# A change to a kernel

A Trainium2 kernel in raw Bass. Each change is traced through the code before it is run; then its result is given, and at the end why.

## The inputs

From the reference program:

~~~python
D_MODEL = 1024
BATCH = 1
SEQ = 256
DEPTH = 1
DEC_BATCH = 1
DEC_SEQ = 1024
PAST_LEN = 128
D_A = 1024
A_CHUNK = 128
A_GROUPS = 8
A_GROUP_DIM = D_A // A_GROUPS
D_B = 1024
B_HEAD_DIM = 128
B_HEADS = D_B // B_HEAD_DIM
B_CHUNK = 16
N_EXPERTS = 16
EXPERT_FF = 1024
CAPACITY_FACTOR = 2
EPS = 1e-6
SPLIT_SIZES = (D_A, D_A, D_B, D_B, D_B, D_B, D_B, D_MODEL, D_MODEL)
D_IN = 2 * D_A + 5 * D_B + 2 * D_MODEL
kernel_name = "hybrid_gmlp_hgrn2_ec_encoder"
_drawn_inputs = setup_inputs
def setup_inputs(seed: int = 0) -> dict:
    key = jax.random.key(seed)
    ks = jax.random.split(key, 20)
    f32 = jnp.float32
    def nrm(k, shape, scale):
        return jax.random.normal(k, shape, f32) * scale
    return {
        'x_prompt': nrm(ks[0], (BATCH, SEQ, D_MODEL), 1.0),
        'x_sample': nrm(ks[1], (DEC_BATCH, DEC_SEQ, D_MODEL), 1.0),
        'norm1_g': 1.0 + nrm(ks[2], (DEPTH, D_MODEL), 0.02),
        'w_in': nrm(ks[3], (DEPTH, D_MODEL, D_IN), D_MODEL ** -0.5),
        'a_vnorm_g': 1.0 + nrm(ks[4], (DEPTH, D_A), 0.02),
        'a_spatial_w': nrm(ks[5], (DEPTH, A_GROUPS, A_CHUNK, A_CHUNK), A_CHUNK ** -0.5),
        'a_spatial_b': 1.0 + nrm(ks[6], (DEPTH, A_GROUPS, A_CHUNK), 0.02),
        'b_lb_logits': 1.0 + nrm(ks[7], (2, DEPTH, D_B), 0.1),
        'b_onorm_g': 1.0 + nrm(ks[8], (DEPTH, B_HEAD_DIM), 0.02),
        'w_branch_a': nrm(ks[9], (DEPTH, D_A, D_MODEL), D_A ** -0.5),
        'w_branch_b': nrm(ks[10], (DEPTH, D_B, D_MODEL), D_B ** -0.5),
        'w_out': nrm(ks[11], (DEPTH, D_MODEL, D_MODEL), D_MODEL ** -0.5),
        'norm2_g': 1.0 + nrm(ks[12], (DEPTH, D_MODEL), 0.02),
        'w_router': nrm(ks[13], (DEPTH, D_MODEL, N_EXPERTS), D_MODEL ** -0.5),
        'w_exp_gate': nrm(ks[14], (DEPTH, N_EXPERTS, D_MODEL, EXPERT_FF), D_MODEL ** -0.5),
        'w_exp_up': nrm(ks[15], (DEPTH, N_EXPERTS, D_MODEL, EXPERT_FF), D_MODEL ** -0.5),
        'w_exp_down': nrm(ks[16], (DEPTH, N_EXPERTS, EXPERT_FF, D_MODEL), EXPERT_FF ** -0.5),
        'final_g': 1.0 + nrm(ks[17], (D_MODEL,), 0.02),
    }
def setup_inputs(seed=0):
    import zlib
    import numpy as np
    out = dict(_drawn_inputs(seed))
    spreads = {}
    factors = {'a_vnorm_g': 5.754,
     'a_spatial_b': 5.931,
     'b_onorm_g': 4.906,
     'norm2_g': 3.549,
     'final_g': 2.871}
    for name, (base, spread) in spreads.items():
        noise = np.random.default_rng([zlib.crc32(name.encode()), seed]).standard_normal(out[name].shape)
        drawn = base * np.exp(spread * noise) if base else spread * noise
        out[name] = __import__('jax').numpy.asarray(drawn.astype(out[name].dtype))
    for name, factor in factors.items():
        out[name] = (out[name] * factor).astype(out[name].dtype)
    return out
~~~

## The kernel

This version passes the check below. Parts that the changes do not touch are left out, as marked.

~~~python
from contextlib import ExitStack
import concourse.bass as bass
from concourse import mybir
F32 = mybir.dt.float32
F32R = mybir.dt.float32r
U32 = mybir.dt.uint32
I32 = mybir.dt.int32
U8 = mybir.dt.uint8
ALU = mybir.AluOpType
ACT = mybir.ActivationFunctionType
AX = mybir.AxisListType
P = 128
D = 1024
KC = D // P
T_PROMPT = 256
T_SAMPLE = 1024
T = T_PROMPT + T_SAMPLE
NT = T // P
# ... lines 19 to 21 left out
NE = 16
CAP_S = 2 * T_SAMPLE // NE
CAP_P = 2 * T_PROMPT // NE
SLOTS = CAP_S + CAP_P
EPS = 1e-6
PART = 320
PARTS = T // PART
LEVELS = 7
CREDIT = 8
COL_U, COL_V, COL_Q, COL_I, COL_ZF, COL_ZB, COL_GO, COL_GA, COL_GB = (j * D for j in range(9))
SEQS = ((0, NT_PROMPT), (NT_PROMPT, NT))
def cols(w, c0):
    return w.rearrange("(k p) n -> p k n", p=P)[:, :, bass.ds(c0, P)]
class Stage:
# ... lines 36 to 47 left out
    def sb(self, name, shape, dt=F32):
        return self.ctx.enter_context(self.nc.sbuf_tensor(f"{self.name}_{name}", shape, dt))
# ... lines 50 to 54 left out
    def stand(self, eng):
        self.waited = self.waited or self.sem("waited")
        eng.sem_inc(self.waited, 1)
    def block(self):
        return self.nc.Block()
class WeightStream:
    def __init__(self, st, per):
        self.st, self.per = st, per
# ... lines 63 to 76 left out
    def load(self, sp, r, t, src):
# ... lines 78 to 80 left out
        self.st.stand(sp)
# ... lines 82 to 94 left out
    def multiply(self, nc, pe, r, t, part, x_hi, x_lo):
# ... lines 96 to 100 left out
        out, c = self.out[b][:, 0:PART], slice(part * PART, (part + 1) * PART)
        for k in range(KC):
            nc.tensor.matmul(out, self.hi[s][:, k, :], x_hi[:, k, c], start=(k == 0), stop=False)
            nc.tensor.matmul(out, self.hi[s][:, k, :], x_lo[:, k, c], start=False, stop=False)
            mm = nc.tensor.matmul(out, self.lo[s][:, k, :], x_hi[:, k, c], start=False, stop=(k == KC - 1))
        mm.then_inc(self.group_done, 1)
# ... lines 107 to 113 left out
    def pe_credit(self, pe):
        pe.sem_inc(self.group_done, PARTS * CREDIT)
    def act_credit(self, act):
        act.sem_inc(self.hi_ready, CREDIT)
        for b in range(2):
            act.sem_inc(self.bank_free[b], CREDIT)
    def pool_credit(self, pool):
        pool.sem_inc(self.lo_ready, CREDIT)
def norm_in(nc, C, x_prompt, x_sample, norm1_g, h_hi, h_lo):
    PAIRS = NT // 2
    with Stage(nc, "n1") as st:
# ... lines 125 to 133 left out
        with st.block() as block:
# ... lines 135 to 161 left out
            def _(dve):
                def scale(t):
                    dve.wait_ge(ssq_ready, t + 1)
                    nc.vector.tensor_scalar(var[:, t:t + 1], ssq[:, t:t + 1], 1.0 / D, EPS, ALU.mult,
                                            ALU.add).then_inc(var_ready, 1)
# ... lines 167 to 171 left out
                    nc.vector.scalar_tensor_tensor(out=xn[:, t % 2, :], in0=x[:, t, :], scalar=rstd[:, t:t + 1],
                                                   in1=gain[:], op0=ALU.mult, op1=ALU.mult).then_inc(xn_ready, 1)
                dve.wait_ge(gain_loaded, 16)
                scale(0)
                for t in range(NT):
# ... lines 177 to 179 left out
                    c = slice(t * P, (t + 1) * P)
# ... lines 181 to 183 left out
            def _(pe):
                for t in range(NT):
# ... lines 186 to 188 left out
                    for k in range(KC):
                        mm = nc.tensor.transpose(xT[:, t % 2, k, :], xn[:, t % 2, k * P:(k + 1) * P], C.ident[:])
                    mm.then_inc(xT_ready, 1)
def constants(nc, C, st, b_lb_logits, b_onorm_g, a_vnorm_g):
    C.ident = st.sb("ident", [P, P])
    C.ones = st.sb("ones", [P, P])
    C.eps = st.sb("eps", [P, 1])
    C.mask = st.sb("mask", [P, LEVELS + 1, P], U8)
    C.lb = st.sb("lb", [P, 2, HEADS])
    C.one_minus_lb = st.sb("one_minus_lb", [P, 2, HEADS])
    C.onorm = st.sb("onorm", [P, 1])
    C.vnorm = st.sb("vnorm", [P, GROUPS])
    with Stage(nc, "const") as s:
        logits = s.sb("logits", [P, 2, HEADS])
        top, expo, prob = (s.sb(n, [P, 2, HEADS]) for n in ("top", "expo", "prob"))
        same = s.sb("same", [P, LEVELS + 1, P])
        diff = s.sb("diff", [P, LEVELS + 1, P])
        cut = s.sb("cut", [P, LEVELS + 1, P])
        loaded, filled, half, made, lb_step = (s.sem(n) for n in ("loaded", "filled", "half", "made", "lb_step"))
        expo_ready = s.sem("expo_ready")
        with s.block() as block:
# ... lines 210 to 216 left out
            def _(pool):
# ... lines 218 to 221 left out
                for l in range(LEVELS):
# ... lines 223 to 225 left out
                    nc.gpsimd.affine_select(out=blocks, in_=ones, compare_op=ALU.is_ge, fill=0.0, base=0,
                                            pattern=[[-b, P // b], [0, b]], channel_multiplier=1).then_inc(half, 1)
                pool.wait_ge(half, LEVELS)
                for l in range(LEVELS):
# ... lines 230 to 232 left out
                    nc.gpsimd.affine_select(out=ones, in_=blocks, compare_op=ALU.is_ge, fill=0.0, base=b - 1,
                                            pattern=[[b, P // b], [0, b]], channel_multiplier=-1).then_inc(made, 1)
            @block.vector
            def _(dve):
                dve.wait_ge(made, LEVELS)
                nc.vector.tensor_copy(C.ident[:], same[:, 0, :])
                nc.vector.tensor_copy(C.mask[:, 0, :], same[:, 0, :])
                nc.vector.tensor_tensor(diff[:, 1:, :], same[:, 1:, :], same[:, 0:LEVELS, :], ALU.subtract).then_inc(lb_step, 1)
# ... lines 241 to 249 left out
                nc.vector.tensor_tensor(prob[:], expo[:], top[:], ALU.mult).then_inc(lb_step, 1)
                dve.wait_ge(lb_step, 5)
                nc.vector.tensor_tensor(C.lb[:], prob[:], prob[:], ALU.subtract).then_inc(lb_step, 1)
                dve.wait_ge(lb_step, 6)
                nc.vector.tensor_scalar(C.one_minus_lb[:], C.lb[:], -1.0, 1.0, ALU.mult, ALU.add)
            @block.scalar
            def _(act):
                act.wait_ge(lb_step, 3)
# ... lines 258 to 263 stand in the diff
    order = (COL_I, COL_Q, COL_ZF, COL_ZB, COL_GO)
# ... lines 265 to 283 stand in the diff
        DIAG, KTF, KTB, STATE, OUT, ONES = 0, 8, 9, 10, 11, 12
        NQ = 2 * (LEVELS + 1)
        NY = 3
        state_f = [c for a, z in SEQS for c in range(a, z - 1)]
        state_b = [c for a, z in SEQS for c in range(z - 1, a, -1)]
        firsts_f, firsts_b = [a for a, _ in SEQS], [z - 1 for _, z in SEQS]
        after = {j: [j] for j in range(STEPS)}
        def sp_round(sp, r):
            for t, c in enumerate(order):
                W.load(sp, r, t, cols(w_in, c + r * P))
        def store(sp, g):
            sp.wait_ge(s["y_ready"], NY * (g + 1) + CREDIT)
            st.stand(sp)
            sp.dma_start(yb_dram[bass.ds(g * P, P), :], y[:]).then_inc(s["y_stored"], 16)
        def act_buffers(act, r, t):
            if t == TI:
                act.wait_ge(s["v_step"], r + CREDIT)
            if t == TQ:
                act.wait_ge(s["gla_step"], STEPS * (r - 1) + DIAG + 1 + 2 * STEPS)
                act.wait_ge(s["Q_ready"], NQ * (r - 1) + 2 + 2 * NQ)
            if t == TZF:
                act.wait_ge(s["gla_step"], STEPS * (r - 1) + KTF + 1 + 2 * STEPS)
                act.wait_ge(s["Q_ready"], NQ * (r - 1) + 4 + 2 * NQ)
# ... lines 307 to 313 stand in the diff
            out, free = W.result(act, r, t, part)
            c = slice(part * PART, (part + 1) * PART)
            if t == TI:
                nc.scalar.activation(vT[:, c], out, ACT.Copy).then_inc(free, 1)
            elif t == TQ:
                nc.scalar.activation(q[:, c], out, ACT.Copy).then_inc(free, 1)
            elif t in (TZF, TZB):
                f, k = ((f_f, k_f), (f_b, k_b))[t == TZB]
                nc.scalar.activation(f[:, c], out, ACT.Sigmoid)
                nc.scalar.activation(k[:, c], out, ACT.Sigmoid, scale=-1.0).then_inc(free, 1)
# ... lines 324 to 335 stand in the diff
                out, free = W.result(dve, r, TGO, part)
                c = slice(part * PART, (part + 1) * PART)
                nc.vector.tensor_tensor(so[:, c], out, so[:, c], ALU.mult).then_inc(free, 1)
        def pe_values(pe, r):
            for b in range(2):
                pe.wait_ge(W.bank_free[b], PARTS // 2 * (W.per * r + TI + 1) + CREDIT)
            pe.wait_ge(s["y_ready"], NY * r + CREDIT)
            for c in range(NT):
                mm = nc.tensor.transpose(bank_cols(0, c), vT[:, c * P:(c + 1) * P], C.ident[:])
            mm.then_inc(s["v_step"], 1)
        def act_values(act, r):
            act.wait_ge(s["v_step"], r + 1 + CREDIT)
            act.wait_ge(s["gla_step"], STEPS * (r - 1) + OUT + 1 + 2 * STEPS)
            nc.scalar.activation(v[:].rearrange("p (c t) -> p c t", t=P), Gc[:, 0:NT, :], ACT.Copy).then_inc(s["v_ready"], 1)
        def gla_at(g, step):
            return STEPS * g + step + 1 + 2 * STEPS
        def pe_step(pe, g, j):
            base = 3 * (j % 2)
            if j == DIAG:
                pe.wait_ge(s["v_ready"], g + 1)
                pe.wait_ge(s["k_sum_ready"], g + 1)
                for c in range(NT):
                    t = slice(c * P, (c + 1) * P)
                    mm = nc.tensor.matmul(bank_cols(0, c), k_sum[:, t], q[:, t], start=True, stop=True)
            elif j <= LEVELS:
# ... lines 361 to 382 stand in the diff
                    t = slice(c * P, (c + 1) * P)
                    mm = nc.tensor.matmul(Gc[:, n, :], Kt[:, t], v[:, t], start=True, stop=True)
            elif j == OUT:
                pe.wait_ge(s["S_ready"], 16 * (g + 1))
                pe.wait_ge(s["A_merged"], 8 * g + 8)
                pe.wait_ge(s["Q_ready"], NQ * g + NQ + 2 * NQ)
                for c in range(NT):
                    t = slice(c * P, (c + 1) * P)
                    terms = [(v[:, t], A[:, t])]
                    if c not in firsts_f:
                        terms.append((S_f[:, c, :], Q_f[:, t]))
                    if c not in firsts_b:
                        terms.append((S_b[:, c, :], Q_b[:, t]))
                    for n, (lhs, rhs) in enumerate(terms):
                        mm = nc.tensor.matmul(bank_cols(0, c), lhs, rhs, start=(n == 0), stop=(n == len(terms) - 1))
            else:
                pe.wait_ge(s["sq_ready"], g + 1)
                for a in range(0, T, 512):
                    z = min(a + 512, T)
                    mm = nc.tensor.matmul(G[:, 3 + a // 512, :, :].rearrange("p c t -> p (c t)")[:, 0:z - a],
                                          C.ones[:], sq[:, a:z], start=True, stop=True)
            mm.then_inc(s["gla_step"], 1)
# ... lines 405 to 411 left out
                        for j in after[n]:
                            pe_step(pe, g, j)
            if project:
                pe_values(pe, r)
        def act_gla(act, g, j):
            if j in (KTF, KTB):
# ... lines 418 to 423 stand in the diff
                act.wait_ge(s["gla_step"], gla_at(g, OUT))
                nc.scalar.activation(sq[:].rearrange("p (c t) -> p c t", t=P), Gc[:, 0:NT, :],
                                     ACT.Square).then_inc(s["sq_ready"], 1)
            elif j == ONES:
                act.wait_ge(s["gla_step"], gla_at(g, ONES))
                nc.scalar.activation(rt[:].rearrange("p (c t) -> p c t", t=P), Gc[:, 12:12 + NT, :], ACT.Sqrt,
# ... lines 430 to 440 left out
                        act_move(act, r, t, part)
                    if gla:
                        for j in after.get(PARTS * t + part, ()):
                            act_gla(act, g, j)
            if project:
                act_values(act, r)
# ... lines 447 to 455 stand in the diff
                if not gla:
                    continue
# ... lines 458 to 472 stand in the diff
        def total_of(F, tot, l):
            return F[:] if l == 0 else tot[:, tot_at[l - 1]:tot_at[l]]
# ... lines 475 to 481 stand in the diff
            dve.wait_ge(s["rt_ready"], g + CREDIT)
            nc.vector.tensor_tensor(Q_f[:], q[:], f_f[:], ALU.mult).then_inc(s["Q_ready"], 1)
            nc.vector.tensor_tensor(Q_b[:], q[:], f_b[:], ALU.mult).then_inc(s["Q_ready"], 1)
            for l in range(1, LEVELS + 1):
                if l >= 2:
                    dve.wait_ge(s["tot_ready"], 2 * (LEVELS * g + l - 1))
                for F, tot in ((f_f, tot_f), (f_b, tot_b)):
                    two = level_total(F, tot, l)
                    nc.vector.tensor_tensor(total_of(F, tot, l), two[:, :, 0], two[:, :, 1], ALU.mult).then_inc(s["tot_ready"], 1)
        def dve_merge(dve, g, j):
            if j == DIAG:
                dve.wait_ge(s["A_clear"], 1)
            else:
                dve.wait_ge(s["A_merged"], 8 * g + j)
            dve.wait_ge(s["gla_step"], gla_at(g, j))
            st.stand(dve)
            for out, c0, c1 in spans(3 * (j % 2)):
                n = c1 - c0
                cp = nc.vector.copy_predicated(A[:, c0 * P:c1 * P].rearrange("p (c t) -> p c t", t=P),
                                               C.mask[:, j, :].unsqueeze(1).broadcast_to([P, n, P]), out)
# ... lines 502 to 507 stand in the diff
                half = pairs(Q[:], b)[:, :, side, :]
                nc.vector.tensor_tensor(half, half, over(total[:, :, 1 - side], b), ALU.mult).then_inc(s["Q_ready"], 1)
        def dve_states(dve, g):
            dve.wait_ge(s["gla_step"], gla_at(g, STATE))
            totf, totb = total_of(f_f, tot_f, LEVELS), total_of(f_b, tot_b, LEVELS)
            runs = [(n, c, c + 1, S_f, totf, c in firsts_f) for n, c in enumerate(state_f)]
            runs += [(n + len(state_f), c, c - 1, S_b, totb, c in firsts_b) for n, c in enumerate(state_b)]
            half = len(state_f)
            for i in range(half):
                for n, c, to, S, tot, first in (runs[i], runs[i + half]):
                    done = 2 * i + (S is S_b)
                    if not first:
                        dve.wait_ge(s["S_ready"], 16 * g + done - 1)
                    if first:
                        nc.vector.tensor_copy(S[:, to, :], Gc[:, n, :]).then_inc(s["S_ready"], 1)
                    else:
                        nc.vector.scalar_tensor_tensor(out=S[:, to, :], in0=S[:, c, :], scalar=tot[:, c:c + 1],
                                                       in1=Gc[:, n, :], op0=ALU.mult, op1=ALU.add).then_inc(s["S_ready"], 1)
        def dve_output(dve, g):
# ... lines 527 to 533 stand in the diff
            dve.wait_ge(s["y_ready"], NY * g + 2 + CREDIT)
            nc.vector.tensor_tensor(y3, Gc[:, 0:NT, :], y3, ALU.mult).then_inc(s["y_ready"], 1)
        def dve_round(dve, r, g, project, gla):
# ... lines 537 to 545 stand in the diff
                dve_project(dve, r)
                dve_output_gate(dve, r)
        with st.block() as block:
            @block.sync
            def _(sp):
                sp.sem_inc(s["y_stored"], 16 * CREDIT)
                sp_round(sp, 0)
# ... lines 553 to 556 left out
                sp.wait_ge(s["y_stored"], 16 * (HEADS + CREDIT))
            @block.scalar
            def _(act):
                W.act_credit(act)
                act.sem_inc(s["rt_ready"], CREDIT)
                act_round(act, 0, None, True, False)
                with act.Fori(0, HEADS - 1) as g:
                    act_round(act, g + 1, g, True, True)
                act_round(act, None, HEADS - 1, False, True)
# ... lines 566 to 572 stand in the diff
                    pool_round(pool, g + 1, g, True, True)
                pool_round(pool, None, HEADS - 1, False, True)
            @block.tensor
            def _(pe):
                W.pe_credit(pe)
                pe.sem_inc(s["gla_step"], 2 * STEPS)
                pe.sem_inc(s["v_step"], CREDIT)
# ... lines 580 to 584 left out
            def _(dve):
                dve.sem_inc(s["Q_ready"], 2 * NQ)
                dve.sem_inc(s["y_ready"], CREDIT)
# ... lines 588 to 593 left out
def gmlp(nc, C, w_in, w_s, b_s, h_hi, h_lo, ya_dram):
    PER, ROUNDS = 2, GROUPS // 2
    with Stage(nc, "gm") as st:
        W = WeightStream(st, PER)
        v = st.sb("v", [P, GROUPS, T])
        act_out = [st.sb(f"act_out{t}", [P, T]) for t in range(PER)]
        vn = [st.sb(f"vn{t}", [P, T]) for t in range(PER)]
        ya = [st.sb(f"ya{t}", [P, T]) for t in range(PER)]
        sq = ya
# ... lines 603 to 607 left out
        G = st.ps("G", [P, 6, 4, P])
# ... lines 609 to 617 left out
        def pe_turn_v(pe, r, t):
# ... lines 619 to 622 left out
            for c in range(NT):
                mm = nc.tensor.transpose(out[:, c, :], act_out[t][:, c * P:(c + 1) * P], C.ident[:])
            mm.then_inc(s["v_turned"], 1)
# ... lines 626 to 641 left out
        def dve_v_round(dve, r):
            for t in range(PER):
# ... lines 644 to 646 left out
                nc.vector.tensor_copy(chunks(v[:, bass.ds(n, 1), :].rearrange("p a t -> p (a t)")), out).then_inc(s["v_copied"], 1)
                dve.wait_ge(s["v_squared"], n + 1)
                nc.vector.tensor_reduce(ssq[:, bass.ds(n, 1), :].rearrange("p a c -> p (a c)"), chunks(sq[t][:]),
                                        AX.X, ALU.add).then_inc(s["v_summed"], 1)
        def pool_v_round(pool, r):
            for t in range(PER):
# ... lines 653 to 656 left out
                src = v[:, bass.ds(n, 1), :].rearrange("p a t -> p (a t)")
                nc.gpsimd.tensor_tensor(sq[t][:], src, src, ALU.mult).then_inc(s["v_squared"], 1)
        def pool_split(pool, r, t):
            W.split_lo(nc, pool, r, t)
        def sp_u_round(sp, i):
            for t in range(PER):
# ... lines 663 to 665 left out
                st.stand(sp)
                sp.dma_start(ws[t][:], w_s[bass.ds(n, 1)].rearrange("g t s -> (g t) s")).then_inc(ws_loaded[t], 16)
                sp.wait_ge(s["mix_scaled"], n - 1 + CREDIT)
                st.stand(sp)
                sp.dma_start(bias[t][:], b_s[bass.ds(n, 1), :].broadcast_to([P, P])).then_inc(bias_loaded[t], 16)
        def sp_store(sp, i):
            for t in range(PER):
                n = PER * i + t
                sp.wait_ge(s["ya_ready"], n + 1 + CREDIT)
                st.stand(sp)
                sp.dma_start(ya_dram[bass.ds(n * P, P), :], ya[t][:]).then_inc(ya_stored[t], 16)
        def pe_u_round(pe, i):
            for t in range(PER):
                n = PER * i + t
                out, turned = bank_set(t)
                for part in range(PARTS):
                    W.multiply(nc, pe, ROUNDS + i, t, part, h_hi, h_lo)
                    if part == 0:
                        pe.wait_ge(ws_loaded[t], 16 * (i + 1))
                        pe.wait_ge(s["wsT_ready"], n - 1 + CREDIT)
                        nc.tensor.transpose(turned, ws[t][:], C.ident[:]).then_inc(s["ws_turned"], 1)
                    if part == 2:
# ... lines 688 to 690 left out
                        for c in range(NT):
                            mm = nc.tensor.matmul(out[:, c, :], vn[t][:, c * P:(c + 1) * P], wsT[t][:], start=True, stop=True)
                        mm.then_inc(s["mixed"], 1)
# ... lines 694 to 704 left out
        def dve_u_round(dve, i):
            for t in range(PER):
# ... lines 707 to 709 left out
                vg = chunks(v[:, bass.ds(n, 1), :].rearrange("p a t -> p (a t)"))
                nc.vector.tensor_tensor(chunks(vn[t][:]), vg, over(rstd[:], P), ALU.mult).then_inc(s["vn_ready"], 1)
# ... lines 712 to 714 left out
                nc.vector.scalar_tensor_tensor(out=chunks(ya[t][:]), in0=out, scalar=C.vnorm[:, bass.ds(n, 1)],
                                               in1=bias[t][:].unsqueeze(1).broadcast_to([P, NT, P]),
                                               op0=ALU.mult, op1=ALU.add).then_inc(s["mix_scaled"], 1)
                W.moved(dve, ROUNDS + i, t)
                dve.wait_ge(s["mix_scaled"], n + 1 + CREDIT)
                nc.vector.tensor_tensor(ya[t][:], ya[t][:], act_out[t][:], ALU.mult).then_inc(s["ya_ready"], 1)
        with st.block() as block:
            @block.sync
            def _(sp):
                for t in range(PER):
                    sp.sem_inc(ya_stored[t], 16 * CREDIT)
# ... lines 726 to 736 left out
            def _(act):
                W.act_credit(act)
                act.sem_inc(s["wsT_ready"], CREDIT)
# ... lines 740 to 758 left out
            def _(pe):
                W.pe_credit(pe)
                for n in ("v_turned", "ws_turned", "mixed"):
                    pe.sem_inc(s[n], CREDIT)
# ... lines 763 to 769 left out
            def _(dve):
                for n in ("v_copied", "v_summed", "mix_scaled", "ya_ready"):
                    dve.sem_inc(s[n], CREDIT)
# ... lines 773 to 775 left out
                nc.vector.tensor_reduce(var[:], ssq[:].rearrange("p g c -> p c g"), AX.X, ALU.add).then_inc(s["rstd_ready"], 1)
                dve.wait_ge(s["rstd_ready"], 1)
                nc.vector.tensor_scalar(var[:], var[:], 1.0 / D, EPS, ALU.mult, ALU.add).then_inc(s["var_ready"], 1)
# ... lines 779 to 783 left out
def split_rows(nc, st, sp=None, act=None, pool=None, dve=None, S=None):
# ... lines 785 to 801 left out
def merge(nc, name, w_in, col_gate, w_branch, y_dram, m_in, m_out, h_hi, h_lo):
    PER = 2
    GATE, BRANCH = 0, 1
    with Stage(nc, name) as st:
        W = WeightStream(st, PER)
        y_hi = st.sb("y_hi", [P, KC, T], F32R)
        y_lo = st.sb("y_lo", [P, KC, T], F32R)
        sg, m, m_prev = (st.sb(n, [P, T]) for n in ("sg", "m", "m_prev"))
        s = {n: st.sem(n) for n in ("y_hi_ready", "y_lo_even", "y_lo_odd", "added", "m_stored", "m_prev_loaded")}
        S = (y_dram, (m, m_prev), y_hi, y_lo, [st.sem("y_loaded0"), st.sem("y_loaded1")],
             s["y_hi_ready"], s["y_lo_even"], s["y_lo_odd"])
# ... lines 813 to 816 left out
        def sp_tail(sp, r):
# ... lines 818 to 821 left out
            sp.dma_start(m_out[bass.ds(r * P, P), :], m[:]).then_inc(s["m_stored"], 16)
        def sp_prev(sp, r):
            if adds:
                sp.wait_ge(s["added"], PARTS * (r + CREDIT))
                st.stand(sp)
                sp.dma_start(m_prev[:], m_in[bass.ds(r * P, P), :]).then_inc(s["m_prev_loaded"], 16)
# ... lines 828 to 835 left out
        def dve_round(dve, r):
# ... lines 837 to 840 left out
            for part in range(PARTS):
                c = slice(part * PART, (part + 1) * PART)
                out, free = W.result(dve, r, BRANCH, part)
                nc.vector.tensor_tensor(m[:, c], out, sg[:, c], ALU.mult).then_inc(free, 1)
                if adds:
                    W_done = PARTS // 2 * (PER * r + BRANCH) + part // 2 + 1 + CREDIT
                    dve.wait_ge(W.bank_free[(PARTS * BRANCH + part) % 2], W_done)
                    nc.vector.tensor_tensor(m[:, c], m[:, c], m_prev[:, c], ALU.add).then_inc(s["added"], 1)
        with st.block() as block:
            @block.sync
            def _(sp):
                sp.sem_inc(s["m_stored"], 16 * CREDIT)
# ... lines 853 to 893 left out
            def _(dve):
                dve.sem_inc(s["added"], PARTS * CREDIT)
# ... lines 896 to 900 left out
def residual(nc, C, x_prompt, x_sample, w_out, m_dram, x2):
    PER, ROUNDS = 2, KC // 2
    with Stage(nc, "wo") as st:
        W = WeightStream(st, PER)
        m_hi = st.sb("m_hi", [P, KC, T], F32R)
        m_lo = st.sb("m_lo", [P, KC, T], F32R)
        o = [st.sb(f"o{t}", [P, T]) for t in range(PER)]
        G = st.ps("G", [P, 6, 4, P])
        Gc = G[:].rearrange("p b c t -> p (b c) t")
        s = {n: st.sem(n) for n in ("m_hi_ready", "m_lo_even", "m_lo_odd", "turned", "added", "x_loaded")}
        S = (m_dram, o, m_hi, m_lo, [st.sem("m_loaded0"), st.sem("m_loaded1")],
             s["m_hi_ready"], s["m_lo_even"], s["m_lo_odd"])
        def pe_turn(pe, r, t):
            W.moved(pe, r, t)
            pe.wait_ge(s["added"], PER * r + t - 1 + CREDIT)
            for c in range(NT):
                mm = nc.tensor.transpose(Gc[:, 12 * t + c, :], o[t][:, c * P:(c + 1) * P], C.ident[:])
            mm.then_inc(s["turned"], 1)
# ... lines 919 to 932 left out
        with st.block() as block:
# ... lines 934 to 963 left out
            def _(pe):
                W.pe_credit(pe)
                pe.sem_inc(s["turned"], CREDIT)
# ... lines 967 to 973 left out
            def _(dve):
                dve.sem_inc(s["added"], CREDIT)
                split_rows(nc, st, dve=dve, S=S)
                dve.wait_ge(s["x_loaded"], 32)
                with dve.Fori(0, ROUNDS) as r:
                    for t in range(PER):
                        n = PER * r + t
                        dve.wait_ge(s["turned"], n + 1 + CREDIT)
                        x = x2[:, :, bass.ds(n * P, P)]
                        nc.vector.tensor_tensor(x, Gc[:, 12 * t:12 * t + NT, :], x, ALU.add).then_inc(s["added"], 1)
def route(nc, C, norm2_g, w_router, x2, x3, h2, aff):
    with Stage(nc, "rt") as st:
# ... lines 986 to 989 left out
        small = {n: st.sb(n, [P, 2]) for n in ("ssq", "var", "std", "rstd", "neg_max", "total", "inv")}
# ... lines 991 to 998 left out
        def tile_of(x, t):
            return x[:, bass.ds(t, 1), :].rearrange("p a d -> p (a d)")
        with st.block() as block:
            @block.sync
            def _(sp):
                for b in range(2):
                    sp.sem_inc(h_stored[b], 16 * CREDIT)
                sp.dma_start(gain[:], norm2_g.broadcast_to([P, D])).then_inc(s["loaded"], 16)
                sp.dma_start(wr[:], w_router.rearrange("(k p) e -> p k e", p=P)).then_inc(s["loaded"], 16)
                for dst, a, z in ((x3[0], 0, NT_PROMPT), (x3[1], NT_PROMPT, NT)):
                    sp.dma_start(dst.rearrange("(t p) d -> p t d", p=P), x2[:, a:z, :]).then_inc(s["x3_stored"], 16)
# ... lines 1010 to 1012 left out
                with sp.Fori(0, NT // 2 - 1) as i:
                    for b in range(2):
                        sp.wait_ge(s["h_ready"], 2 * i + b + 3 + CREDIT)
                        st.stand(sp)
                        sp.dma_start(h2[1][bass.ds((2 * i + b) * P, P), :], h[b][:]).then_inc(h_stored[b], 16)
# ... lines 1018 to 1021 left out
            def _(act):
                act.sem_inc(s["hT_ready"], CREDIT)
                act.sem_inc(s["ssq_ready"], CREDIT)
                with act.Fori(0, NT // 2) as i:
                    for b in range(2):
# ... lines 1027 to 1029 left out
                        st.stand(act)
# ... lines 1031 to 1039 left out
                    for b in range(2):
                        n = 2 * i + b
                        act.wait_ge(s["max_ready"], n + 1)
                        nc.scalar.activation(expo[:, b, :], logits[:, b, 0:NE], ACT.Exp, bias=small["neg_max"][:, b:b + 1],
                                             accum_out=small["total"][:, b:b + 1]).then_inc(s["exp_ready"], 1)
            @block.tensor
            def _(pe):
                pe.sem_inc(s["logits_ready"], CREDIT)
                with pe.Fori(0, NT // 2) as i:
                    for b in range(2):
# ... lines 1050 to 1052 left out
                        for k in range(KC):
                            mm = nc.tensor.transpose(turned[:, b, k, :], h[b][:, k * P:(k + 1) * P], C.ident[:])
                        mm.then_inc(s["h_turned"], 1)
                    for b in range(2):
# ... lines 1057 to 1059 left out
                        for k in range(KC):
                            mm = nc.tensor.matmul(logits[:, b, 0:NE], hT[b][:, k, :], wr[:, k, :], start=(k == 0), stop=(k == KC - 1))
                        mm.then_inc(s["logits_ready"], 1)
                    for b in range(2):
# ... lines 1064 to 1066 left out
                        nc.tensor.transpose(affT[0:NE, b, 0:P], prob[:, b, :], C.ident[:]).then_inc(s["aff_turned"], 1)
            @block.vector
            def _(dve):
                for n in ("var_ready", "h_ready", "prob_ready", "aff_ready"):
                    dve.sem_inc(s[n], CREDIT)
                dve.wait_ge(s["loaded"], 32)
                with dve.Fori(0, NT // 2) as i:
                    for b in range(2):
# ... lines 1075 to 1077 left out
                        nc.vector.tensor_scalar(one["var"], one["ssq"], 1.0 / D, EPS, ALU.mult, ALU.add).then_inc(s["var_ready"], 1)
# ... lines 1079 to 1082 left out
                        nc.vector.scalar_tensor_tensor(out=h[b][:], in0=tile_of(x2, n), scalar=one["rstd"], in1=gain[:],
                                                       op0=ALU.mult, op1=ALU.mult).then_inc(s["h_ready"], 1)
                    for b in range(2):
# ... lines 1086 to 1090 left out
                        nc.vector.reciprocal(one["inv"], one["total"]).then_inc(s["inv_ready"], 1)
# ... lines 1092 to 1097 left out
def experts(nc, C, aff, h2, x3, w_g, w_u, w_d):
# ... lines 1099 to 1108 left out
    BANKX = 3
# ... lines 1110 to 1120 left out
    with Stage(nc, "ex") as st:
# ... lines 1122 to 1139 left out
        X = st.ps("X", [P, 3, 512])
# ... lines 1141 to 1215 left out
        def dve_sum(dve, e, t, first):
            halves = out[t % BANKS][:, 0:2 * SLOTS].rearrange("p (two c) -> p c two", two=2)
            if t < FIRST_DOWN:
                j = t // 2
                dst = (gs, us)[t % 2][:, j % 2, :]
                dve.wait_ge(s["h_made" if t % 2 else "u_gated"], KC * e + j - 1 + CR)
            else:
                d = t - FIRST_DOWN
                dst = yT[:, d % 2, :]
# ... lines 1225 to 1288 left out
        def pe_turn_x(pe, e):
            pe.wait_ge(s["gathered_s"], 16 * (e + 1))
            pe.wait_ge(s["gathered_p"], 16 * (e + 1))
            for k in range(KC):
                dst = X[:, k // BANKX, (k % BANKX) * SLOTS:(k % BANKX + 1) * SLOTS]
                nc.tensor.transpose(dst[:, 0:CAP_S], x_s[:, k * P:(k + 1) * P], C.ident[:])
                mm = nc.tensor.transpose(dst[:, CAP_S:], x_p[:, k * P:(k + 1) * P], C.ident[0:CAP_P, 0:CAP_P])
# ... lines 1296 to 1301 left out
        def pe_tile(pe, e, t):
# ... lines 1303 to 1307 left out
            B = xT if t < FIRST_DOWN else hT
            for k in range(KC):
# ... lines 1310 to 1312 left out
                mm = nc.tensor.matmul(bank[:, SLOTS:2 * SLOTS], w_lo[i][:, k, :], B[:, k, 0:SLOTS], start=False,
# ... lines 1314 to 1490 left out
~~~

## The check

Each version is built for the chip and then run in the instruction-level simulator with its race detector on. The run must end, and the outputs must be finite and agree with the reference within bounds. A version can fail by a data race, a semaphore race, a deadlock, NaN or inf, wrong values, a read of memory that it has not written, or a refusal by the build. The simulator fills memory that was never written with NaN and refuses most reads of bytes that still belong to an earlier tile.

## Change 1, to the kernel above

~~~diff
--- before.py
+++ after.py
@@ -258,6 +258,9 @@
                 nc.scalar.activation(expo[:], logits[:], ACT.Exp).then_inc(expo_ready, 1)
 def pairs(ap, b):
     return ap.rearrange("p (n two b) -> p n two b", two=2, b=b)
+def crossed(both, row, t0, n, b):
+    ap = both[:]
+    return bass.AP(tensor=ap.tensor, offset=ap.offset + t0, ap=[list(ap.ap[0]), [2 * b, n // (2 * b)], [row + b, 2], [1, b]])
 def over(ap, n):
     return ap.unsqueeze(2).broadcast_to([P, ap.shape[1], n])
 def hgrn2(nc, C, w_in, h_hi, h_lo, yb_dram):
@@ -265,19 +268,28 @@
     TI, TQ, TZF, TZB, TGO = range(5)
     with Stage(nc, "hg") as st:
         W = WeightStream(st, len(order))
-        q, f_f, f_b, k_f, k_b, vT, v, so = (st.sb(n, [P, T]) for n in ("q", "f_f", "f_b", "k_f", "k_b", "vT", "v", "so"))
-        Q_f, Q_b, A, tot_f, tot_b, Kt_f, Kt_b, y = (st.sb(n, [P, T]) for n in ("Q_f", "Q_b", "A", "tot_f", "tot_b", "Kt_f", "Kt_b", "y"))
+        q, vT, v, so, A, Kt_f, Kt_b = (st.sb(n, [P, T]) for n in ("q", "vT", "v", "so", "A", "Kt_f", "Kt_b"))
+        f_f, f_b, tot_f, tot_b = (st.sb(n, [P, T]) for n in ("f_f", "f_b", "tot_f", "tot_b"))
+        Q = st.sb("Q", [P, 2, T])
+        Q_b, Q_f = Q[:, 0, :], Q[:, 1, :]
+        K_odd, K_even, K_rest = (st.sb(n, [P, T]) for n in ("K_odd", "K_even", "K_rest"))
+        k_f, k_b, K_f, K_b = K_odd, K_even, K_even, K_rest
         S_f = st.sb("S_f", [P, NT, P])
         S_b = st.sb("S_b", [P, NT, P])
-        k_sum, sq, rt = Kt_f, tot_f, tot_b
+        k_sum, sq, rt, y = Kt_f, tot_f, tot_b, Kt_b
         G = st.ps("G", [P, 6, 4, P])
         Gc = G[:].rearrange("p b c t -> p (b c) t")
+        def K_at(j):
+            return (K_even, K_odd)[j % 2]
+        def quarters(x, j):
+            n = 4 if j < LEVELS else 2
+            return x[:].rearrange("p (m n b) -> p m n b", n=n, b=1 << (j - 1)), n
         def bank_cols(base, c):
             return Gc[:, 4 * base + c, :]
         def spans(base):
             return [(G[:, base + j, 0:min(4, NT - 4 * j), :], 4 * j, min(4 * j + 4, NT)) for j in range(3)]
         names = ("v_ready", "gates_ready", "Q_ready", "K_ready",
-                 "tot_ready", "k_sum_ready", "A_merged", "gla_step", "v_step", "Kt_ready", "S_ready", "sq_ready",
+                 "tot_ready", "k_sum_ready", "K_copied", "A_merged", "gla_step", "v_step", "Kt_ready", "S_ready", "sq_ready",
                  "rt_ready", "y_ready", "y_stored", "A_clear", "sg_ready")
         s = {n: st.sem(n) for n in names}
         STEPS = 13
@@ -307,7 +319,7 @@
             if t == TZB:
                 act.wait_ge(s["gla_step"], STEPS * (r - 1) + KTB + 1 + 2 * STEPS)
             if t in (TZF, TZB):
-                act.wait_ge(s["K_ready"], 2 * LEVELS * (r - 1) + 2 + 2 * 2 * LEVELS)
+                act.wait_ge(s["K_ready"], LEVELS * (r - 1) + 1 + 2 * LEVELS)
             if t == TGO:
                 act.wait_ge(s["y_ready"], NY * r + CREDIT)
         def act_move(act, r, t, part):
@@ -324,12 +336,17 @@
             else:
                 nc.scalar.activation(so[:, c], out, ACT.Sigmoid).then_inc(s["sg_ready"], 1)
         def dve_project(dve, r):
-            for z, (f, k, t) in enumerate(((f_f, k_f, TZF), (f_b, k_b, TZB))):
+            every = [x[:].rearrange("p (n two) -> p n two", two=2) for x in (K_odd, K_even, K_rest)]
+            odd, even, rest = every
+            for z, (f, k, t) in enumerate(((f_f, odd, TZF), (f_b, even, TZB))):
                 lb, om = C.lb[:, z, bass.ds(r, 1)], C.one_minus_lb[:, z, bass.ds(r, 1)]
                 for b in range(2):
                     dve.wait_ge(W.bank_free[b], PARTS // 2 * (W.per * r + t + 1) + CREDIT)
                 nc.vector.tensor_scalar(f[:], f[:], om, lb, ALU.mult, ALU.add).then_inc(s["gates_ready"], 1)
-                nc.vector.tensor_scalar(k[:], k[:], om, None, ALU.mult).then_inc(s["gates_ready"], 1)
+                nc.vector.tensor_scalar(rest[:, :, 1 - z], k[:, :, 1 - z], om, None, ALU.mult).then_inc(s["gates_ready"], 1)
+                if z:
+                    dve.wait_ge(s["gates_ready"], 6 * r + 2)
+                nc.vector.tensor_scalar(odd[:, :, z], k[:, :, z], om, None, ALU.mult).then_inc(s["gates_ready"], 1)
         def dve_output_gate(dve, r):
             for part in range(PARTS):
                 dve.wait_ge(s["sg_ready"], PARTS * r + part + 1)
@@ -361,22 +378,20 @@
                 pe.wait_ge(s["Q_ready"], NQ * g + 2 * j + 2 * NQ)
                 if j == 1:
                     pe.wait_ge(s["rt_ready"], g + CREDIT)
-                    pe.wait_ge(s["gates_ready"], 4 * (g + 1))
+                    pe.wait_ge(s["gates_ready"], 6 * (g + 1))
                 else:
-                    pe.wait_ge(s["K_ready"], 2 * LEVELS * g + 2 * (j - 1) + 4 * LEVELS)
+                    pe.wait_ge(s["K_ready"], LEVELS * g + j - 1 + 2 * LEVELS)
                     pe.wait_ge(s["A_merged"], 8 * g + j - 1)
                 b = 1 << (j - 1)
                 for c in range(NT):
-                    t = slice(c * P, (c + 1) * P)
-                    out = pairs(bank_cols(base, c), b)
-                    nc.tensor.matmul(out[:, :, 1, :], k_f[:, t], pairs(Q_f[:, t], b)[:, :, 1, :], start=True, stop=True)
-                    mm = nc.tensor.matmul(out[:, :, 0, :], k_b[:, t], pairs(Q_b[:, t], b)[:, :, 0, :], start=True, stop=True)
+                    mm = nc.tensor.matmul(bank_cols(base, c), K_at(j)[:, c * P:(c + 1) * P], crossed(Q, T, c * P, P, b),
+                                          start=True, stop=True)
             elif j in (KTF, KTB):
                 pe.wait_ge(s["A_merged"], 8 * g + j - 1)
-                pe.wait_ge(s["K_ready"], 2 * LEVELS * g + 2 * LEVELS + 4 * LEVELS)
-                K = (k_f, k_b)[j == KTB]
+                pe.wait_ge(s["K_ready"], LEVELS * g + LEVELS + 2 * LEVELS)
+                k = (K_f, K_b)[j == KTB]
                 for c in range(NT):
-                    mm = nc.tensor.transpose(bank_cols(base, c), K[:, c * P:(c + 1) * P], C.ident[:])
+                    mm = nc.tensor.transpose(bank_cols(base, c), k[:, c * P:(c + 1) * P], C.ident[:])
             elif j == STATE:
                 pe.wait_ge(s["Kt_ready"], 2 * g + 2)
                 for n, (Kt, c) in enumerate([(Kt_f, c) for c in state_f] + [(Kt_b, c) for c in state_b]):
@@ -418,6 +433,8 @@
                 act.wait_ge(s["gla_step"], gla_at(g, j))
                 Kt = (Kt_f, Kt_b)[j == KTB]
                 base = 12 * (j % 2)
+                if j == KTB:
+                    act.wait_ge(s["y_stored"], 16 * (g + CREDIT))
                 nc.scalar.activation(Kt[:].rearrange("p (c t) -> p c t", t=P), Gc[:, base:base + NT, :],
                                      ACT.Copy).then_inc(s["Kt_ready"], 1)
             elif j == OUT:
@@ -447,9 +464,9 @@
         def pool_round(pool, r, g, project, gla):
             levels = list(range(1, LEVELS + 1))
             if gla:
-                pool.wait_ge(s["gates_ready"], 4 * (g + 1))
+                pool.wait_ge(s["gates_ready"], 6 * (g + 1))
                 pool.wait_ge(s["gla_step"], gla_at(g - 1, STATE))
-                nc.gpsimd.tensor_tensor(k_sum[:], k_f[:], k_b[:], ALU.add).then_inc(s["k_sum_ready"], 1)
+                nc.gpsimd.tensor_tensor(k_sum[:], K_odd[:], K_rest[:], ALU.add).then_inc(s["k_sum_ready"], 1)
             for t in range(len(order)):
                 if project:
                     W.split_lo(nc, pool, r, t)
@@ -458,15 +475,27 @@
                 for j in levels[2 * t:2 * t + 2]:
                     pool_level(pool, g, j)
         def pool_level(pool, g, j):
-            b = 1 << (j - 1)
-            pool.wait_ge(s["gla_step"], gla_at(g, j))
+            pool.wait_ge(s["K_copied"], LEVELS * g + j)
             if j >= 2:
-                pool.wait_ge(s["K_ready"], 2 * LEVELS * g + 2 * (j - 1) + 4 * LEVELS)
+                pool.wait_ge(s["K_ready"], LEVELS * g + j - 1 + 2 * LEVELS)
+            else:
+                pool.wait_ge(s["k_sum_ready"], g + 1)
             pool.wait_ge(s["tot_ready"], 2 * (LEVELS * g + j))
-            for K, F, tot, side in ((k_f, f_f, tot_f, 0), (k_b, f_b, tot_b, 1)):
-                total = level_total(F, tot, j)
-                half = pairs(K[:], b)[:, :, side, :]
-                nc.gpsimd.tensor_tensor(half, half, over(total[:, :, 1 - side], b), ALU.mult).then_inc(s["K_ready"], 1)
+            (old, n), (new, _), (rest, _) = quarters(K_at(j), j), quarters(K_at(j + 1), j), quarters(K_rest, j)
+            for i in range(n):
+                F, tot = ((f_f, tot_f), (f_b, tot_b))[i % 2]
+                total = total_of(F, tot, j - 1).rearrange("p (m n) -> p m n", n=n)[:, :, i ^ 1]
+                dst = new if i in (0, 3) else rest
+                op = nc.gpsimd.tensor_tensor(dst[:, :, i, :], old[:, :, i, :], over(total, 1 << (j - 1)), ALU.mult)
+            op.then_inc(s["K_ready"], 1)
+        def dve_copy(dve, g, j):
+            if j >= 2:
+                dve.wait_ge(s["gla_step"], gla_at(g, j - 1))
+                dve.wait_ge(s["K_ready"], LEVELS * g + j - 1 + 2 * LEVELS)
+                st.stand(dve)
+            (new, n), (rest, _) = quarters(K_at(j + 1), j), quarters(K_rest, j)
+            c = slice(1, 3) if n == 4 else slice(1, 2)
+            nc.vector.tensor_copy(new[:, :, c, :], rest[:, :, c, :]).then_inc(s["K_copied"], 1)
         tot_at = [0]
         for l in range(1, LEVELS + 1):
             tot_at.append(tot_at[-1] + (T >> l))
@@ -475,7 +504,7 @@
         def level_total(F, tot, j):
             return total_of(F, tot, j - 1).rearrange("p (n two) -> p n two", two=2)
         def dve_start(dve, g):
-            dve.wait_ge(s["gates_ready"], 4 * (g + 1))
+            dve.wait_ge(s["gates_ready"], 6 * (g + 1))
             for b in range(2):
                 dve.wait_ge(W.bank_free[b], PARTS // 2 * (W.per * g + TQ + 1) + CREDIT)
             dve.wait_ge(s["gla_step"], gla_at(g - 1, OUT))
@@ -502,6 +531,7 @@
             cp.then_inc(s["A_merged"], 1)
         def dve_level(dve, g, j):
             b = 1 << (j - 1)
+            dve.wait_ge(s["gla_step"], gla_at(g, j))
             dve.wait_ge(s["Q_ready"], NQ * g + 2 * j + 2 * NQ)
             for Q, F, tot, side in ((Q_f, f_f, tot_f, 1), (Q_b, f_b, tot_b, 0)):
                 total = level_total(F, tot, j)
@@ -527,7 +557,6 @@
             dve.wait_ge(s["rt_ready"], g + 1 + CREDIT)
             nc.vector.reciprocal(rt[:], rt[:]).then_inc(s["y_ready"], 1)
             dve.wait_ge(s["y_ready"], NY * g + 1 + CREDIT)
-            dve.wait_ge(s["y_stored"], 16 * (g + CREDIT))
             y3, rt3 = (x[:].rearrange("p (c t) -> p c t", t=P) for x in (y, rt))
             nc.vector.scalar_tensor_tensor(out=y[:], in0=rt[:], scalar=C.onorm[:], in1=so[:], op0=ALU.mult,
                                            op1=ALU.mult).then_inc(s["y_ready"], 1)
@@ -537,9 +566,11 @@
             if gla:
                 dve_start(dve, g)
                 for j in range(LEVELS + 1):
-                    dve_merge(dve, g, j)
                     if j:
                         dve_level(dve, g, j)
+                    if j < LEVELS:
+                        dve_copy(dve, g, j + 1)
+                    dve_merge(dve, g, j)
                 dve_states(dve, g)
                 dve_output(dve, g)
             if project:
@@ -566,7 +597,7 @@
             @block.gpsimd
             def _(pool):
                 W.pool_credit(pool)
-                pool.sem_inc(s["K_ready"], 4 * LEVELS)
+                pool.sem_inc(s["K_ready"], 2 * LEVELS)
                 nc.gpsimd.memset(A[:], 0.0).then_inc(s["A_clear"], 1)
                 pool_round(pool, 0, None, True, False)
                 with pool.Fori(0, HEADS - 1) as g:
~~~

### Trace

1. Hunks in order.
 - `crossed` is added: a hand-built access pattern over a two-plane tensor.
 - Allocation: `Q` is [P, 2, T]; `K_odd`, `K_even`, `K_rest` replace `k_f`, `k_b`; `y` becomes `Kt_b`; semaphore `K_copied` is new.
 - `act_buffers`: the `K_ready` threshold is rescaled.
 - `dve_project`: six `gates_ready` increments per round, four of them on ops in strided halves.
 - `pe_step`: one matmul per chunk per level; KTF and KTB read `K_f`, `K_b`.
 - `act_gla`: KTB waits on `y_stored`.
 - `pool_round`, `pool_level`, `dve_copy`: quarter scheme, one `K_ready` per level.
 - `dve_level` gains a `gla_step` wait; `dve_output` loses `y_stored`; `dve_round` is reordered; the `K_ready` credit is 14.

2. Space. Before: 16 tensors of [P, T]. After: 7 + 4 + 2 (`Q`) + 3 = 16. There is no growth.

3. Does `crossed` name the right columns? `Q[:]` has row 2T = 2560 elements, T = 1280. With t0 = 128c the dims are [2b, 64/b], [T + b, 2], [1, b]. For b = 1, side 0 reads plane 0 at 0, 2, ..., and side 1 reads plane 1 at 1, 3, .... For b = 64 it reads plane 0 at 0..63 and plane 1 at 64..127. Plane 0 is `Q_b`, plane 1 `Q_f`, as the old two matmuls had. The largest index, for c = 9, is 1280 + 1279 = 2559, inside the row. The partition dim is copied from dim 0, so the rule on the Trainium skill's SBUF page about partitions is kept; the step 1344 fits 16 bits. Three free dims plus the partition fit the 4-D form. The output is flat [P, 128] against a [P, n, 2, b] operand with 128 elements; whether the builder compares shapes beyond the count is not printed.

4. Is the single matmul equal after masking? `K_at(1)` is `K_odd`. `dve_project` with z = 0 puts k_f at odd positions into `rest` and scales even positions of `K_odd`. With z = 1 it puts k_b at even positions into `rest` and k_b at odd positions into `K_odd`. So `K_odd` is (k_f, k_b) by side and `K_rest` is (k_b, k_f). A side-1 query against side-0 keys gives k_f·Q_f, and a side-0 query against side-1 keys gives k_b·Q_b. The same-side products are not in the cross-half mask of `diff`, and `copy_predicated` drops them. `k_sum = K_odd + K_rest` is k_f + k_b everywhere.

5. WAR in `dve_project`: the z = 0 op reads `K_odd` odd positions and is increment 6r + 2. The z = 1 write of those positions follows `dve.wait_ge(s["gates_ready"], 6 * r + 2)`. The consumers wait 6(g + 1), all six. The write to even positions of `K_odd` touches elements disjoint from the read in flight.

6. Level 1 by hand (n = 4, b = 1). `K_odd` quarters are f b f b; `K_rest` b f b f. The pool scales q0 into `K_even` q0, q3 into `K_even` q3, and q1 and q2 into `K_rest`. The DVE copied rest q1 (f) and q2 (b) to `K_even` first. Result: `K_even` f f b b, `K_rest` b b f f, which is the level 2 layout. The factor is f for even i and b for odd i, from sibling `i ^ 1`, as the old `1 - side`.
 Level 6: 1280/32 = 40 totals, m = 10. Level 7: n = 2, 20 totals, m = 10. q0 goes to `K_even`, q1 to rest, and the copy brings rest q1 (f) to `K_even`. `K_even` is all k_f, `K_rest` all k_b, matching `K_f, K_b = K_even, K_rest`.

7. Ordering of the level buffers. `dve_copy(j)` writes the buffer of `K_at(j - 1)`. Its readers at level j - 1 are PE step j - 1 and pool level j - 1; the waits are `gla_at(g, j - 1)` and `LEVELS * g + j - 1 + 2 * LEVELS`. For j = 2, g = 0 that is 15 = 14 + 1. The pool's write to the same buffer waits `K_copied`, which comes after those waits. The pool's write of rest q1, q2 also follows `K_copied`, so after the copy read them. At j = 1 the raw k_b in `K_even` was read before `gates_ready` 6(g + 1), which `dve_start` waits on, and the pool waits `k_sum_ready` before writing `K_rest`.

8. Only the last of four pool ops increments `K_ready`. Can an earlier one be unfinished? The four touch disjoint outputs and none reads another's output. The Trainium skill's GPSIMD page says each core finishes its share of N before starting N + 1, and completion needs all eight cores. The last completion therefore covers the earlier ones. Data produced by one level is read by the next only after `K_ready`.

9. Round boundary. Act writes `K_odd` for r = g + 1 after KTF of g. PE step 7 precedes it, and PE KTF waited for `K_ready` 7g + 7 + 14, so pool level 7 has read `K_odd`. Act writes `K_even` after KTB, later than the KTF transposes of it. `K_rest` is read by KTB; does `dve_project` of g + 1 overwrite it too early? In `dve_round` it follows `dve_output`, which needs `rt_ready` g + 1, given after ONES. Closed. For r = 0 the Act threshold is -7 + 1 + 14 = 8 ≤ 14; for r = 1 it is 15.

10. Is there a cycle? DVE order at j is level j, copy j + 1, merge j. Level j needs PE step j, which needs `A_merged` 8g + j - 1, merges 0..j - 2, done in earlier iterations. Copy j + 1 needs pool level j, which needs `K_copied` j from iteration j - 1. PE step j + 1 already needed pool level j. KTF needs seven merges and `K_ready` 7; copy 7 is issued at j = 6. Pool level 2 needs gla step 1 only, so `split_lo` for t = 1 is earlier than before. No cycle.

11. `Q` in place: the DVE now updates before merging, and the PE reads both planes at step j. The line `dve.wait_ge(s["gla_step"], gla_at(g, j))` in `dve_level` replaces the order the merge gave. `dve_start` rewrites `Q` after OUT of g - 1.

12. `y` over `Kt_b`. Act's KTB write for g waits 16(g + 8): credit 128 plus stores 0..g - 1. The `y` write follows ONES of g, after STATE read `Kt_b`. Store g - 1 is thus ordered before it through Act, `Kt_ready` and the PE, which covers the removed wait. The SP loop is partly left out; store g - 1 needs only `y_ready` of g - 1, reached before pass g + 1's KTB, unless unseen lines place it later.

13. Other reuse. `sq` over `tot_f` is written after OUT, which needs `Q_ready` to the last level; the pool's last read of `tot_f` precedes `K_ready` 7, waited on at KTF. `f_f` is overwritten after KTF, later than pool level 1.

14. Operands. The pool tensor_tensor patterns have two free dims, all in SBUF; the copy has at most three. `Q_f[:]` is now an index on an access pattern; slices of this kind occur on rearranged ones already. `K_copied` has one incrementing engine and one waiting engine.

15. Forecast: no fault found. The riskiest new access is the DVE copy into the buffer PE and pool read one level earlier, closed by the two waits in `dve_copy`. What remains is builder acceptance of the 4-D moving operand against a flat output, and the unprinted SP loop. The version is expected to pass.

Verdict before the run: it passes the check (chance of passing: 83 in 100).

### Result

The version passed the check.

## Why change 1 passed

A near version failed with a data race:

~~~text
RaceCondition: Single-core race (core 0)
WRITE(hg_K_odd) without proper synchronization with prior op READ(hg_K_odd) which is DVE instruction #131, but this WRITE is only synchronized with DVE instructions through #129.
Prior Instruction I-4471 : DVE TensorScalarPtr out=[dt.float32@hg_K_rest_set+1:[[1280, 128], [2, 640]]] in=[dt.float32@hg_K_odd_set+1:[[1280, 128], [2, 640]], dt.float32@all_one_minus_lb_set:[[16, 128], [1, 1]]] op0=AluOpType.mult reverse0=False op1=AluOpType.bypass reverse1=False apply_transpose=False is_tensor_scalar_addr=False is_scalar_tensor_tensor=False is_tensor_tensor_scan=False negate_second_output=False  update:S[hg_gates_ready]++1
[cut]
~~~

From that version to this one:

~~~diff
--- before.py
+++ after.py
@@ -345,4 +345,6 @@
                 nc.vector.tensor_scalar(f[:], f[:], om, lb, ALU.mult, ALU.add).then_inc(s["gates_ready"], 1)
                 nc.vector.tensor_scalar(rest[:, :, 1 - z], k[:, :, 1 - z], om, None, ALU.mult).then_inc(s["gates_ready"], 1)
+                if z:
+                    dve.wait_ge(s["gates_ready"], 6 * r + 2)
                 nc.vector.tensor_scalar(odd[:, :, z], k[:, :, z], om, None, ALU.mult).then_inc(s["gates_ready"], 1)
         def dve_output_gate(dve, r):
@@ -477,4 +479,6 @@
             if j >= 2:
                 pool.wait_ge(s["K_ready"], LEVELS * g + j - 1 + 2 * LEVELS)
+            else:
+                pool.wait_ge(s["k_sum_ready"], g + 1)
             pool.wait_ge(s["tot_ready"], 2 * (LEVELS * g + j))
             (old, n), (new, _), (rest, _) = quarters(K_at(j), j), quarters(K_at(j + 1), j), quarters(K_rest, j)
~~~

The tightest place is the reuse of `K_odd` in `dve_project`. With z = 0, `rest[:, :, 1 - z]` takes the raw k_f values from the odd positions of `K_odd`. With z = 1, `odd[:, :, z]` overwrites those positions with scaled k_b. Both are DVE instructions. `dve.wait_ge(s["gates_ready"], 6 * r + 2)` orders them: the gate op gives 6r + 1 and the read gives 6r + 2.

The near version lacked that wait. Its message names the prior read as DVE instruction #131, out `hg_K_rest_set+1` and in `hg_K_odd_set+1`, both with pattern `[2, 640]`. That is the z = 0 op at odd positions. The write is known to be synchronized only through #129. The message as shown does not print the writer; it is likely the z = 1 `odd[:, :, z]` op, the printed DVE write to those same positions that the added wait stands in front of. The deciding rule comes from the message: queue order on the DVE does not order a write behind an earlier read, so a wait or an explicit drain must cover it.

The level buffers hold as well: `dve_copy` waits on `gla_at(g, j - 1)` and on `K_ready` before it rewrites the buffer read one level earlier.

On a chip. No chip run of this version is shown, and a pass in the simulator leaves that open.

The trace in hindsight. The forecast was right. Step 5 decided it, with the right wait and the right count 6r + 2. Two side remarks are false and one is loose. Step 8: "the last of four pool ops"; at level 7 `quarters` gives n = 2, so two ops. Step 10: "Pool level 2 needs gla step 1 only"; at g = 0 it also waits for `K_copied` 2, `K_ready` 15 and `tot_ready` 4. Step 12, the loose one: "reached before pass g + 1's KTB" is true but too weak a bound; the wait 16(g + 8) precedes KTB of pass g, and `y_ready` of g - 1 is reached before that. Step 12 also rested on left-out SP lines, and step 10's remark on `split_lo` was a guess. The result settles for this check that the builder takes the `crossed` operand with a flat output, and that the SP loop causes no deadlock.

To carry over. When a raw Bass change makes one buffer serve two values on one engine, find each read of the old value and require, before the later write of the same positions, a semaphore wait that covers that read (at its own count or at that of a later compute instruction of the same engine) or an explicit drain.
